# A change to a kernel

A Trainium2 kernel in Tile for eight cores. Each change is traced through the code before it is run; then its result is given, and at the end why.

## The inputs

From the reference program:

~~~python
D_MODEL = 2048
BATCH = 1
SEQ = 256
DEPTH = 2
CHUNK = 64
MIX_A = D_MODEL
MIX_B = D_MODEL
MIX = MIX_A + MIX_B
H_A = 8
DV_A = MIX_A // H_A
DK_A = DV_A // 2
QK_A = H_A * DK_A
H_B = 8
DB = MIX_B // H_B
CONV_W = 4
LRU_C = 8.0
EPS = 1e-6
SEG_SIZES = [2 * QK_A, MIX_A, MIX_A, MIX_A, H_A, H_A, MIX_B, MIX_B]
SPLIT_AT = [int(s) for s in np.cumsum(SEG_SIZES)[:-1]]
N_IN = int(sum(SEG_SIZES))
kernel_name = "hymba_style_mlstm_rglru_trunk"
_drawn_inputs = setup_float32
def setup_float32(seed: int = 0) -> dict:
    key = jax.random.key(0)
    ks = jax.random.split(key, 20)
    f32 = jnp.float32
    n = lambda k, shp: jax.random.normal(k, shp, f32)
    u_lam = jax.random.uniform(ks[13], (DEPTH, MIX_B), f32, 0.9, 0.999)
    s_lam = u_lam ** (1.0 / LRU_C)
    return {
        "x": n(ks[0], (BATCH, SEQ, D_MODEL)),
        "norm_g": 1.0 + 0.02 * n(ks[1], (DEPTH, D_MODEL)),
        "w_in": n(ks[2], (DEPTH, D_MODEL, N_IN)) * (D_MODEL ** -0.5),
        "i_bias": 0.1 * n(ks[3], (DEPTH, H_A)),
        "f_bias": jnp.linspace(3.0, 6.0, H_A, dtype=f32)[None, :] + 0.1 * n(ks[4], (DEPTH, H_A)),
        "qk_conv": n(ks[5], (DEPTH, CONV_W, 2 * QK_A)) * (CONV_W ** -0.5),
        "head_norm_g": 1.0 + 0.02 * n(ks[6], (DEPTH, MIX_A)),
        "lru_conv_w": n(ks[7], (DEPTH, CONV_W, MIX_B)) * (CONV_W ** -0.5),
        "lru_conv_b": 0.02 * n(ks[8], (DEPTH, MIX_B)),
        "w_a": n(ks[9], (DEPTH, H_B, DB, DB)) * (DB ** -0.5),
        "b_a": 0.02 * n(ks[10], (DEPTH, MIX_B)),
        "w_x": n(ks[11], (DEPTH, H_B, DB, DB)) * (DB ** -0.5),
        "b_x": 0.02 * n(ks[12], (DEPTH, MIX_B)),
        "lam": jnp.log(s_lam) - jnp.log1p(-s_lam),
        "w_out": n(ks[14], (DEPTH, MIX, D_MODEL)) * (MIX ** -0.5),
        "final_g": 1.0 + 0.02 * n(ks[15], (D_MODEL,)),
    }
def setup_float32(seed=0):
    import zlib
    import numpy as np
    out = dict(_drawn_inputs(seed))
    spreads = {}
    factors = {'i_bias': 27.637, 'head_norm_g': 4.782, 'b_a': 64.0, 'b_x': 39.946, 'final_g': 7.561}
    for name, (base, spread) in spreads.items():
        noise = np.random.default_rng([zlib.crc32(name.encode()), seed]).standard_normal(out[name].shape)
        drawn = base * np.exp(spread * noise) if base else spread * noise
        out[name] = __import__('jax').numpy.asarray(drawn.astype(out[name].dtype))
    for name, factor in factors.items():
        out[name] = (out[name] * factor).astype(out[name].dtype)
    return out
def setup_inputs():
    return {k: jnp.asarray(v).astype(jnp.bfloat16) for k, v in setup_float32(0).items()}
~~~

## The kernel

This version passes the check below.

~~~python
from concourse import mybir
import concourse.bass as bass
AF = mybir.ActivationFunctionType
ALU = mybir.AluOpType
F32 = mybir.dt.float32
BF = mybir.dt.bfloat16
AX = mybir.AxisListType
ET = mybir.EngineType
MESH = ("core_a", "core_b", "hbm")
EPS = 1e-6
QKSCALE = (128.0 ** -0.5) * 0.25
def input_shard_spec():
    return {
        "w_out": (None, None, MESH),
        "i_bias": (None, MESH),
        "f_bias": (None, MESH),
        "head_norm_g": (None, MESH),
        "lru_conv_w": (None, None, MESH),
        "lru_conv_b": (None, MESH),
        "w_a": (None, MESH, None, None),
        "b_a": (None, MESH),
        "w_x": (None, MESH, None, None),
        "b_x": (None, MESH),
        "lam": (None, MESH),
        "final_g": (MESH,),
    }
def kernel(tc, ins, outs):
    nc = tc.nc
    out = outs[0]
    w_in, w_out = ins["w_in"], ins["w_out"]
    x = ins["x"][0]
    V, A, G, T, S = nc.vector, nc.scalar, nc.gpsimd, nc.tensor, nc.sync
    from contextlib import ExitStack
    with ExitStack() as st:
        cp = st.enter_context(tc.sbuf_pool(name="cp", bufs=1))
        ps = st.enter_context(tc.psum_pool(name="ps", bufs=1))
        def tile(shape, dt, name):
            return cp.tile(shape, dt, name=name)
        def pproj(shape, dt=F32):
            return ps.tile(shape, dt, name="proj", tag="proj", bufs=4)
        def pmix(shape, dt=F32):
            return ps.tile(shape, dt, name="mix", tag="mix", bufs=4)
        st.enter_context(tc.manual_schedule(engines={ET.PE, ET.Activation, ET.SP, ET.DVE, ET.Pool}))
        def t4k():
            return cp.tile([128, 2048], BF, name="t4k", tag="t4k", bufs=3)
        onesb = tile([128, 128], BF, "onesb")
        V.memset(onesb[:], 1.0)
        xt = [t4k(), t4k()]
        def x_half(eng, tb, i):
            eng.dma_start(out=xt[tb][:, i * 1024:(i + 1) * 1024], in_=x[tb * 128:(tb + 1) * 128, i * 1024:(i + 1) * 1024])
        x_half(S, 0, 0)
        prow = tile([128, 128], BF, "prow")
        grow = tile([16, 128], BF, "grow")
        A.dma_start(out=grow[:], in_=ins["norm_g"][0].rearrange("(j p) -> j p", p=128))
        x_half(S, 0, 1)
        x_half(A, 1, 0)
        ident = tile([128, 128], F32, "ident")
        G.memset(ident[:], 0.0)
        G.affine_select(out=ident[:], in_=ident[:], compare_op=ALU.not_equal, fill=1.0,
                        base=0, pattern=[[-1, 128]], channel_multiplier=1)
        identb = tile([128, 128], BF, "identb")
        V.tensor_copy(identb[:], ident[:])
        pid = nc.sync.partition_id()
        pid_v = nc.vector.partition_id()
        rx, send = {}, {}
        for tb in range(2):
            for h in "ba":
                rx[h, 0, tb] = rx[h, 1, tb] = tile([128, 8, 2, 128], BF, f"rx{h}{tb}")
                for l in range(2):
                    send[h, l, tb] = tile([128, 2, 128], BF, f"tx{h}{l}{tb}")
            rx["x", 0, tb] = rx["x", 1, tb] = tile([128, 8, 260], BF, f"rxx{tb}")
            for l in range(2):
                send["x", l, tb] = tile([128, 260], BF, f"txx{l}{tb}")
        gmine = tile([128, 2, 2, 16], BF, "gmine")
        gsend = tile([128, 8, 2, 2, 2], BF, "gsend")
        gall = tile([128, 8, 2, 2, 2], BF, "gall")
        keys = [k for k in rx if k[0] != "x" or k[2] == 0] + [(h, l, 1) for l in range(2) for h in ("xl", "xh")] + ["g"]
        cc = st.enter_context(tc.collective(
            replica_groups=[list(range(8))],
            shared_outs=[rx[h, 0, tb][:] for h in "bax" for tb in range(2)] + [gall[:]], sems=len(keys)))
        sem = dict(zip(keys, cc.sems))
        def xhalves(t):
            return t.rearrange("p r c -> p (r c)").rearrange("p (i r c) -> p i r c", i=2, c=130)
        def gather(h, l, tb):
            lo, hi = {"xl": (0, 130), "xh": (130, 260)}.get(h, (0, 258))
            src, dst = send[h[0], l, tb][:], rx[h[0], l, tb][:]
            if h[0] == "x":
                src = src[:, lo:hi]
                dst = xhalves(dst)[:, lo // 130] if len(h) == 2 else dst[:, :, lo:hi]
            else:
                src = src.rearrange("p a b -> p (a b)")
                dst = dst.rearrange("p r a b -> p r (a b)")
            i32 = mybir.dt.int32
            inc = cc.remote_dma_broadcast_einops(dst.bitcast(i32), src.bitcast(i32), remote_sem=sem[h, l, tb], repeat="R p f -> S p R f")
            cc.wait_inc(sem[h, l, tb], inc, acquire=[dst])
        def gather_g():
            G.tensor_copy(gsend[:].rearrange("p s l j h -> p s (l j) h"), gmine[:].rearrange("p l j (h s) -> p s (l j) h", h=2))
            src, dst = gsend[:].rearrange("p s l j h -> p s (l j h)"), gall[:].rearrange("p r l j h -> p r (l j h)")
            i32 = mybir.dt.int32
            inc = cc.remote_dma_broadcast_einops(dst.bitcast(i32), src.bitcast(i32), remote_sem=sem["g"], rearrange="R P S F -> S P R F")
            cc.wait_inc(sem["g"], inc, acquire=[dst])
        wdma = []
        hold = []
        def sync_dep(d, on):
            tc.add_manual_dep(d.ins, on.ins.name, mybir.DependencyInfo(
                mybir.DependencyClass.Sync, mybir.DependencyReason.DATA), reason="pace")
        def load(dst, src, small=False):
            d = S.dma_start(out=dst, in_=src)
            if len(wdma) >= 3:
                sync_dep(d, wdma[-3])
            for h in hold:
                sync_dep(d, h)
            hold.clear()
            if not small:
                wdma.append(d)
        C_XB, C_CB, C_BA, C_BX, C_LAM, C_HG, C_QK, C_G1 = 0, 16, 20, 24, 28, 32, 36, 52
        NP = 54
        G.dma_start(out=prow[0:16, :], in_=ins["lru_conv_w"].rearrange("l k (s p) -> (l k s) p", p=128))
        for i, nm in enumerate(["lru_conv_b", "b_a", "b_x", "lam", "head_norm_g"]):
            G.dma_start(out=prow[16 + 4 * i:20 + 4 * i, :], in_=ins[nm].rearrange("l (s p) -> (l s) p", p=128))
        ifb = tile([1, 2, 2], BF, "ifb")
        for i, nm in enumerate(["i_bias", "f_bias"]):
            G.dma_start(out=ifb[:, i, :], in_=ins[nm].rearrange("(o l) c -> o (l c)", o=1))
        xs_tok = tile([128, 2, 256], BF, "xs_tok")
        fg = tile([128, 256], BF, "fg")
        W = {}
        def wload(dst, src, parts=2, which=None):
            n = dst.shape[1] // parts
            for i in which or range(parts):
                load(dst[:, i * n:(i + 1) * n], src[:, i * n:(i + 1) * n])
        def win_src(l, off, n):
            return w_in[l, :, bass.ds(pid * n + off, n)].rearrange("(j p) c -> p j c", p=128)
        def wslot(shape):
            return cp.tile(shape, BF, name="wbig", tag="wbig", bufs=10)
        for l in range(2):
            W["xb", l] = wslot([128, 16, 256])
            W["vg", l] = wslot([128, 16, 258])
            W["qk", l] = wslot([128, 16, 2, 128])
            for nm in ["o", "zb", "za", "ob", "oa"]:
                W[nm, l] = wslot([128, 16, 256])
            W["a", l] = tile([128, 2, 256], BF, f"wa{l}")
            W["x", l] = tile([128, 2, 256], BF, f"wx{l}")
        def load_vg(l, lo, hi, small=False):
            load(W["vg", l][:, lo:hi, 0:256], win_src(l, 2048, 256)[:, lo:hi], small)
        def load_group(nm, l):
            if nm == "ob":
                wo_src = w_out[l].rearrange("(j p) c -> p j c", p=128)
                wload(W[nm, l], wo_src[:, 16:32], 2 - l)
            elif nm == "ax":
                load(W["a", l][:], ins["w_a"][l, 0].rearrange("(k p) c -> p k c", p=128), True)
                load(W["x", l][:], ins["w_x"][l, 0].rearrange("(k p) c -> p k c", p=128), True)
            elif nm == "vg":
                for j in range(0, 16, 4):
                    load_vg(l, j, j + 4, j % 8 == 0)
            elif nm == "k":
                wload(W["qk", l][:, :, 1, :], win_src(l, 1024, 128))
            elif nm == "qo":
                for i in range(2):
                    wload(W["qk", l][:, :, 0, :], win_src(l, 0, 128), which=[i])
                    wload(W["o", l], win_src(l, 4096, 256), which=[i])
            else:
                wload(W[nm, l], win_src(l, {"xb": 8208, "zb": 10256, "za": 6144}[nm], 256), 1 if (nm, l) == ("za", 1) else 2)
        def xb0(i):
            load(W["xb", 0][:, 4 * i:4 * i + 4], win_src(0, 8208, 256)[:, 4 * i:4 * i + 4], i < 3)
        xb0(0)
        x_half(S, 1, 1)
        xb0(1)
        for l in range(2):
            S.dma_start(out=gmine[:, l], in_=w_in[l, bass.ds(pid * 256, 256), 8192:8208].rearrange("(j p) c -> p j c", p=128))
        xb0(2)
        xb0(3)
        S.dma_start(out=prow[36:52, :], in_=ins["qk_conv"].rearrange("l k (two c) -> (l k two) c", two=2)[:, bass.ds(pid * 128, 128)])
        S.dma_start(out=prow[52:54, :], in_=ins["norm_g"][1, bass.ds(pid * 256, 256)].rearrange("(j p) -> j p", p=128))
        for nm in ("vg", "ax", "k", "qo", "zb", "za", "ob"):
            load_group(nm, 0)
        def load_oa(l, lo, hi):
            load(W["oa", l][:, lo:hi], w_out[l].rearrange("(j p) c -> p j c", p=128)[:, lo:hi])
        load_oa(0, 0, 9)
        def xb1(lo, hi):
            load(W["xb", 1][:, lo:hi], win_src(1, 8208, 256)[:, lo:hi])
        U = tile([128, 128], F32, "U")
        G.memset(U[:], 1.0)
        G.affine_select(out=U[:], in_=U[:], compare_op=ALU.is_ge, fill=0.0,
                        base=0, pattern=[[1, 128]], channel_multiplier=-1)
        mask = tile([128, 128], F32, "mask")
        G.memset(mask[:], 0.0)
        G.affine_select(out=mask[:], in_=mask[:], compare_op=ALU.is_ge, fill=1e30,
                        base=0, pattern=[[1, 128]], channel_multiplier=-1)
        gather_g()
        ones = tile([128, 128], F32, "ones")
        V.memset(ones[:], 1.0)
        epsc = tile([128, 1], F32, "epsc")
        V.memset(epsc[:], EPS)
        onecol = tile([128, 1], BF, "onecol")
        V.memset(onecol[:], 1.0)
        mhalf = tile([128, 2], F32, "mhalf")
        V.memset(mhalf[:], -0.5)
        tiny = tile([128, 1], F32, "tiny")
        V.memset(tiny[:], 1e-37)
        lnq = tile([128, 1], F32, "lnq")
        V.memset(lnq[:], -1.3862943611198906)
        vext, xpad = [], []
        for l in range(2):
            ve = tile([128, 2, 257], BF, f"vext{l}")
            V.memset(ve[:, :, 256:257], 1.0)
            vext.append(ve)
            d = {}
            for nm in ("qk", "xb"):
                t = tile([128, 2, 260], BF, f"pad{nm}{l}")
                V.memset(t[:, :, 0:4], 0.0)
                d[nm] = t
            xpad.append(d)
        low = tile([128, 128], F32, "low")
        V.memset(low[:], -1e30)
        A.preload_act_table_set("natural_log_exp_and_others")
        pw = pmix([128, 128])
        def warm(n):
            for i in range(n):
                T.matmul(pw[:], onesb[:], onesb[:], start=True, stop=True)
        warm(22)
        gcol = tile([128, 16], F32, "gcol")
        pg = pmix([128, 16], BF)
        T.transpose(pg[:], grow[:], identb[0:16, 0:16])
        V.tensor_copy(gcol[:], pg[:])
        uT0 = [tile([128, 16, 128], BF, f"uT0{tb}") for tb in range(2)]
        ssq = tile([128, 2, 2], F32, "ssq0")
        ssx = tile([128, 2], F32, "ssx")
        def square_x(tb):
            junk = t4k()
            for i in range(2):
                A.activation(junk[:, i * 1024:(i + 1) * 1024], xt[tb][:, i * 1024:(i + 1) * 1024], AF.Square, accum_out=ssq[:, tb, i:i + 1])
        def sum_x(tb):
            V.tensor_add(ssx[:, tb:tb + 1], ssq[:, tb, 0:1], ssq[:, tb, 1:2])
            return ssx[:, tb:tb + 1]
        def load_x(tb, qs=range(4)):
            for q in qs:
                pt = (pproj, pmix)[tb]([128, 4, 128], BF)
                for jj in range(4):
                    j = q * 4 + jj
                    T.transpose(pt[:, jj, :], xt[tb][:, j * 128:(j + 1) * 128], identb[:])
                if (tb, q) == (1, 0):
                    for jj in range(4):
                        A.activation(uT0[tb][:, jj, :], pt[:, jj, :], AF.Copy, scale=gcol[:, jj:jj + 1])
                    continue
                V.tensor_tensor(uT0[tb][:, q * 4:q * 4 + 4, :], pt[:],
                                gcol[:, q * 4:q * 4 + 4].unsqueeze(2).to_broadcast([128, 4, 128]), op=ALU.mult)
        square_x(0)
        load_x(0)
        P = tile([128, NP], F32, "P")
        sp = tile([128, 4], F32, "sp")
        t4 = tile([128, 4], F32, "t4")
        sp4 = tile([128, 4], F32, "sp4")
        hb = tile([128, 8], F32, "hb")
        hg = tile([128, 4], F32, "hg")
        ifbf = tile([128, 2, 2], F32, "ifbf")
        def col(c):
            return P[:, c:c + 1]
        def params():
            pp = pmix([128, NP], BF)
            T.transpose(pp[:], prow[0:NP, :], identb[0:NP, 0:NP])
            V.tensor_copy(P[:], pp[:])
            pi = pmix([128, 4])
            T.matmul(pi[:], onesb[0:1, :], ifb[:].rearrange("o i l -> o (i l)"), start=True, stop=True)
            V.tensor_copy(ifbf[:], pi[:].rearrange("p (i l) -> p l i", i=2))
        def params_soft():
            lam = P[:, C_LAM:C_LAM + 4]
            V.scalar_tensor_tensor(t4[:], lam, -1.0, lam, op0=ALU.mult, op1=ALU.min)
            V.tensor_scalar(sp[:], lam, -1.0, 0.0, op0=ALU.mult, op1=ALU.max)
            V.tensor_scalar(hb[:], P[:, C_BA:C_BA + 8], 0.5, None, op0=ALU.mult)
            V.tensor_scalar(hg[:], P[:, C_HG:C_HG + 4], 0.5, None, op0=ALU.mult)
        def params_act():
            A.activation(t4[:], t4[:], AF.Exp)
            A.activation(t4[:], t4[:], AF.Ln, bias=1.0)
            A.preload_act_table_set("exp_and_others")
        def params_post():
            V.tensor_add(sp[:], sp[:], t4[:])
            V.tensor_scalar(sp4[:], sp[:], 4.0, None, op0=ALU.mult)
        x1h = tile([128, 2, 256], BF, "x1h")
        def tl(shape, dt, name, bufs=2):
            return cp.tile(shape, dt, name=name, tag=name, bufs=bufs)
        class Pair:
            def __init__(self, b0, b1):
                self.l, self.bs = b0.l, (b0, b1)
                self.pq = [None, None]
                self.pad = xpad[self.l]["qk"]
            def proj(self, i, lo, hi):
                if lo == 0:
                    self.pq[i] = pproj([128, 2, 128])
                for blk in self.bs:
                    for j in range(lo, hi):
                        T.matmul(self.pq[i][:, blk.tb, :], W["qk", self.l][:, j, i, :], blk.uT(j),
                                 start=j == 0 and blk.tb == 0, stop=j == 15 and blk.tb == 1)
            def padded(self, i):
                V.tensor_tensor(self.pad[:, i, 4:260], self.pq[i][:].rearrange("p b c -> p (b c)"),
                                rbs[self.l][:].rearrange("p b c -> p (b c)"), op=ALU.mult)
            def convq(self, k):
                if k == 0:
                    self.xq = tl([128, 256], F32, "xq")
                o = self.xq[:]
                src, w = self.pad[:, 0, 1 + k:257 + k], col(C_QK + 8 * self.l + 2 * k)
                if k == 0:
                    V.tensor_scalar(o, src, w, None, op0=ALU.mult)
                else:
                    V.scalar_tensor_tensor(o, src, w, o, op0=ALU.mult, op1=ALU.add)
            def convk(self):
                t = self.kt = tl([128, 4, 256], F32, "kt", 1)
                for k in range(4):
                    A.activation(t[:, k, :], self.pad[:, 1, 1 + k:257 + k], AF.Copy, scale=col(C_QK + 8 * self.l + 2 * k + 1))
                for a, b in ((0, 1), (2, 3), (0, 2)):
                    G.tensor_add(t[:, a, :], t[:, a, :], t[:, b, :])
                self.pc = t[:, 0, :]
            def act(self, i):
                if i == 1:
                    self.th = tl([128, 2, 256], F32, "thqk")
                A.activation(self.th[:, i, :], self.pc if i else self.xq[:], AF.Tanh, scale=0.5)
            def post(self, i):
                if i == 1:
                    self.qk = tl([128, 2, 256], BF, "qkT")
                V.scalar_tensor_tensor(self.qk[:, i, :], self.th[:, i, :], 1.0, self.pc if i else self.xq[:], op0=ALU.add, op1=ALU.mult)
                for blk in self.bs:
                    blk.qk = self.qk[:, :, blk.c0:blk.c1]
        rbs = [tile([128, 2, 128], F32, f"rb{l}") for l in range(2)]
        class Block:
            def __init__(self, l, tb, uT, prev=None):
                self.l, self.tb, self.uT, self.prev = l, tb, uT, prev
                self.c0, self.c1 = tb * 128, (tb + 1) * 128
                self.wd = 128 * (tb + 1)
            def proj(self, nm, ss=range(2), lo=0, hi=16):
                wt = W[nm, self.l]
                if 0 in ss and lo == 0:
                    self.pp = pproj([128, 2, 128])
                for s in ss:
                    for j in range(lo, hi):
                        w = wt[:, j, s, :] if len(wt.shape) == 4 else wt[:, j, s * 128:(s + 1) * 128]
                        T.matmul(self.pp[:, s, :], w, self.uT(j), start=j == 0, stop=j == 15)
            def projj(self, nm, lo, hi):
                wt = W[nm, self.l]
                if lo == 0:
                    self.pp = pproj([128, 2, 128])
                for j in range(lo, hi):
                    for s in range(2):
                        T.matmul(self.pp[:, s, :], wt[:, j, s * 128:(s + 1) * 128], self.uT(j), start=j == 0 and s == 0, stop=j == 15 and s == 1)
            def projh(self, nm, h):
                if h == 0:
                    self.pp = pproj([128, 2, 128])
                for j in range(h, 16, 2):
                    for s in range(2):
                        T.matmul(self.pp[:, s, :], W[nm, self.l][:, j, s * 128:(s + 1) * 128], self.uT(j),
                                 start=j == 0 and s == 0, stop=j == 15 and s == 1)
            def rms(self, ssum):
                ms = self.ms = tl([128, 1], F32, "ms")
                V.tensor_scalar(ms[:], ssum, 1.0 / 2048.0, EPS, op0=ALU.mult, op1=ALU.add)
                self.rc = tl([128, 1], F32, "rc")
                G.tensor_tensor(self.rc[:], ms[:], mhalf[:, 0:1], op=ALU.pow)
            def rms_post(self):
                self.hr = tl([128, 1], F32, "hr")
                V.tensor_scalar(self.hr[:], self.rc[:], 0.5, None, op0=ALU.mult)
                self.dg = tl([128, 2, 128], BF, "dg")
                V.tensor_scalar(self.dg[:, 0, :], ident[:], self.rc[:], None, op0=ALU.mult)
                V.scalar_tensor_tensor(self.dg[:, 1, :], ident[:], self.rc[:], self.dg[:, 0, :], op0=ALU.mult, op1=ALU.subtract)
            def rbc(self):
                prb = pmix([128, 128])
                for i in range(2):
                    T.matmul(prb[:], onesb[:], self.dg[:, i, :], start=i == 0, stop=i == 1)
                rb = rbs[self.l][:, self.tb]
                A.activation(rb, prb[:], AF.Copy)
                self.rb2 = rb.unsqueeze(1).to_broadcast([128, 2, 128])
            def pad(self, nm):
                V.tensor_tensor(xpad[self.l][nm][:, :, 4 + self.c0:4 + self.c1], self.pp[:], self.rb2, op=ALU.mult)
            def convb(self, ks=range(4)):
                l, c0, pad = self.l, self.c0, xpad[self.l]["xb"]
                if 0 in ks:
                    self.xc = tl([128, 2, 128], BF, "xc")
                    self.xa = tl([128, 2, 128], F32, "xa")
                xc, xa = self.xc, self.xa
                for k in ks:
                    for s in range(2):
                        src, w = pad[:, s, c0 + 1 + k:c0 + 129 + k], col(C_XB + 8 * l + 2 * k + s)
                        if k == 0:
                            V.tensor_scalar(xa[:, s, :], src, w, col(C_CB + 2 * l + s), op0=ALU.mult, op1=ALU.add)
                        else:
                            V.scalar_tensor_tensor((xc if k == 3 else xa)[:, s, :], src, w, xa[:, s, :], op0=ALU.mult, op1=ALU.add)
            def gates(self):
                self.gates_mm()
                self.gates_act()
            def gates_mm(self):
                l, xc = self.l, self.xc
                self.pg = []
                for wt in (W["a", l], W["x", l]):
                    pg = pmix([128, 2, 128])
                    self.pg.append(pg)
                    for s in range(2):
                        for k in range(2):
                            T.matmul(pg[:, s, :], wt[:, k, s * 128:(s + 1) * 128], xc[:, k, :], start=k == 0, stop=k == 1)
            def gates_act(self):
                l = self.l
                self.tr = tl([128, 2, 128], F32, "tr")
                self.ti = tl([128, 2, 128], F32, "ti")
                for pg, t, b0 in ((self.pg[0], self.tr, 0), (self.pg[1], self.ti, 4)):
                    for s in range(2):
                        A.activation(t[:, s, :], pg[:, s, :], AF.Tanh, scale=0.5, bias=hb[:, b0 + 2 * l + s:b0 + 2 * l + s + 1])
            def gates_b(self):
                aa = self.aa = tl([128, 2, 128], F32, "aa")
                tq = self.tq = tl([128, 2, 128], F32, "tq")
                tr = self.tr
                for s in range(2):
                    V.tensor_scalar(tr[:, s, :], tr[:, s, :], 1.0, sp4[:, 2 * self.l + s:2 * self.l + s + 1], op0=ALU.add, op1=ALU.mult)
                A.activation(aa[:], tr[:], AF.Exp, scale=-1.0)
                A.activation(tq[:], tr[:], AF.Tanh)
            def gates_post(self):
                ti, aa, tq, xc = self.ti, self.aa, self.tq, self.xc
                a2 = self.a2 = tl([128, 2, 128], F32, "a2")
                G.tensor_mul(ti[:], ti[:], xc[:])
                G.tensor_add(ti[:], ti[:], xc[:])
                V.tensor_mul(a2[:], aa[:], aa[:])
                V.scalar_tensor_tensor(a2[:], a2[:], 1.0, tq[:], op0=ALU.add, op1=ALU.mult)
            def lru_ln(self):
                A.activation(self.a2[:], self.a2[:], AF.Ln, bias=tiny[:])
            def lru_exp(self):
                A.activation(self.a2[:], self.a2[:], AF.Exp, scale=0.5, bias=lnq[:])
                G.tensor_mul(self.ti[:], self.ti[:], self.a2[:])
            def scan(self, ss=range(2)):
                if 0 in ss:
                    self.hB = tl([128, 2, 128], F32, "hB")
                for s in ss:
                    init = 0.0 if self.tb == 0 else self.prev.hB[:, s, 127:128]
                    V.tensor_tensor_scan(self.hB[:, s, :], self.aa[:, s, :], self.ti[:, s, :], init, op0=ALU.mult, op1=ALU.add)
            def gatecols(self):
                l = self.l
                wt = W["vg", l][:].rearrange("p (r j) c -> p r j c", j=2)
                V.tensor_copy(wt[:, :, :, 256:258], gall[:, :, l])
            def vg(self, g2, lo=0, hi=16):
                l = self.l
                if lo == 0:
                    self.pv = pproj([128, 258])
                pv = self.pv
                for j in range(lo, hi):
                    T.matmul(pv[:], self.uT(j), W["vg", l][:, j, :], start=j == 0, stop=j == 15)
            def vg_post(self, g2):
                self.v_out()
                self.g_out(g2)
            def v_out(self):
                A.activation(vext[self.l][:, self.tb, 0:256], self.pv[:, 0:256], AF.Copy, scale=self.rc[:])
            def g_out(self, g2):
                l, pv = self.l, self.pv
                V.scalar_tensor_tensor(g2[:, :, self.tb], pv[:, 256:258], self.rc[:], ifbf[:, l, :], op0=ALU.mult, op1=ALU.add)
            def rmat(self, g2, lf):
                tb = self.tb
                ul = tl([128, 128], F32, "ul")
                R = self.R = tl([128, 129], F32, "R")
                V.tensor_scalar(ul[:], U[:, 0:128], lf[:, tb:tb + 1], None, op0=ALU.mult)
                V.tensor_scalar(R[:, 128:129], lf[:, tb:tb + 1], -1.0, None, op0=ALU.mult)
                yield
                V.scalar_tensor_tensor(R[:, 0:128], ident[:], g2[:, 0, tb:tb + 1], ul[:], op0=ALU.mult, op1=ALU.subtract)
                yield
            def decay(self):
                self.pa = pmix([128, 129])
                T.matmul(self.pa[:], ones[:], self.R[:], start=True, stop=True)
            def decay_post(self):
                tb, prev, pa = self.tb, self.prev, self.pa
                PT = self.PT = tl([128, 256], F32, "PT")
                mbc = self.mbc = tl([128, 129], F32, "mbc")
                j2 = tl([128, 128], F32, "j2")
                V.tensor_tensor_reduce(j2[:], pa[:, 0:128], ident[:], 1.0, 0.0, ALU.mult, ALU.add, mbc[:, 128:129])
                init = 0.0
                if tb == 1:
                    sh = tl([128, 2], F32, "sh")
                    V.tensor_scalar(sh[:], prev.mbc[:, 127:129], prev.ntot[:], None, op0=ALU.subtract)
                    init = sh[:, 0:1]
                else:
                    self.ntot = tl([128, 1], F32, "ntot")
                    V.tensor_copy(self.ntot[:], pa[:, 128:129])
                yield
                V.tensor_tensor_scan(mbc[:, 0:128], low[:], pa[:, 0:128], init, op0=ALU.max, op1=ALU.max)
                yield
                E = self.E = tl([128, 128], F32, "E")
                V.scalar_tensor_tensor(E[:], mbc[:, 0:128], mbc[:, 128:129], mask[:], op0=ALU.subtract, op1=ALU.max)
                yield
                if tb == 1:
                    A.activation(PT[:, 128:256], mbc[:, 0:128], AF.Exp, scale=-1.0, bias=sh[:, 1:2])
                A.activation(PT[:, 0:128], E[:], AF.Exp, scale=-1.0)
                yield
            def floor(self, i2):
                em = self.em = tl([128, 1], F32, "em")
                j2 = tl([128, 128], F32, "j2")
                V.tensor_tensor_reduce(j2[:], self.E[:], ident[:], -2.0, 0.0, ALU.mult, ALU.add, em[:])
                yield
                V.tensor_scalar(em[:], em[:], i2[:, self.tb:self.tb + 1], 87.0, op0=ALU.add, op1=ALU.min)
                A.activation(em[:], em[:], AF.Exp)
                yield
            def score(self):
                wd = self.wd
                pS = pmix([128, 256])
                T.matmul(pS[:, 0:128], self.qk[:, 1, :], self.qk[:, 0, :], start=True, stop=True)
                if self.tb == 1:
                    T.matmul(pS[:, 128:256], self.prev.qk[:, 1, :], self.qk[:, 0, :], start=True, stop=True)
                self.pS = pS
            def score_post(self):
                wd, pS = self.wd, self.pS
                self.sc = tl([128, 256], BF, "sc")
                V.scalar_tensor_tensor(self.sc[:, 0:wd], pS[:, 0:wd], QKSCALE, self.PT[:, 0:wd], op0=ALU.mult, op1=ALU.mult)
            def ogate(self, lo=0, hi=16):
                if lo == 0:
                    self.po = pproj([128, 256])
                for j in range(lo, hi):
                    T.matmul(self.po[:], self.uT(j), W["o", self.l][:, j, :], start=j == 0, stop=j == 15)
            def ogate_post(self):
                self.to = tl([128, 256], F32, "to")
                A.activation(self.to[:], self.po[:], AF.Tanh, scale=self.hr[:])
            def numer(self):
                l, tb = self.l, self.tb
                pn = pmix([128, 257])
                if tb == 1:
                    T.matmul(pn[:], self.sc[:, 128:256], vext[l][:, 0, :], start=True, stop=False)
                T.matmul(pn[:], self.sc[:, 0:128], vext[l][:, tb, :], start=tb == 0, stop=True)
                self.pn = pn
            def numer_post(self):
                pn = self.pn
                hh = self.hh = tl([128, 256], F32, "hh")
                V.scalar_tensor_tensor(hh[:], self.to[:], 1.0, pn[:, 0:256], op0=ALU.add, op1=ALU.mult)
                yield
                bs = tl([128, 6], F32, "bs")
                V.bn_stats(bs[:], hh[:])
                yield
                d2 = tl([128, 1], F32, "d2")
                V.tensor_scalar(d2[:], pn[:, 256:257], pn[:, 256:257], self.em[:], op0=ALU.mult, op1=ALU.max)
                mv = self.mv = tl([128, 2], F32, "mv")
                V.bn_aggr(mv[:], bs[:])
                V.tensor_scalar(d2[:], d2[:], 4.0 * EPS, None, op0=ALU.mult)
                yield
                V.tensor_scalar(d2[:], mv[:, 1:2], d2[:], self.ms[:], op0=ALU.add, op1=ALU.mult)
                rs = self.rs = tl([128, 1], F32, "rs")
                G.tensor_tensor(rs[:], d2[:], mhalf[:, 0:1], op=ALU.pow)
                yield
            def za(self, lo=0, hi=16):
                if lo == 0:
                    self.pz = pproj([128, 256])
                for j in range(lo, hi):
                    T.matmul(self.pz[:], self.uT(j), W["za", self.l][:, j, :], start=j == 0, stop=j == 15)
            def za_act(self):
                self.ta = tl([128, 256], F32, "ta")
                A.activation(self.ta[:], self.pz[:], AF.Tanh, scale=self.hr[:])
            def za_post(self):
                self.zp = tl([128, 256], F32, "zp")
                V.scalar_tensor_tensor(self.zp[:], self.ta[:], 1.0, self.pz[:], op0=ALU.add, op1=ALU.mult)
            def hz(self):
                self.ya = tl([128, 256], BF, "ya")
                V.scalar_tensor_tensor(self.ya[:], self.hh[:], self.mv[:, 0:1], self.zp[:], op0=ALU.subtract, op1=ALU.mult)
            def ya_mul(self):
                V.tensor_scalar(self.ya[:], self.ya[:], self.rs[:], None, op0=ALU.mult)
            def ya_send(self):
                l, tb = self.l, self.tb
                pt = [pmix([128, 128], BF) for s in range(2)]
                for s in range(2):
                    T.transpose(pt[s][:], self.ya[:, s * 128:(s + 1) * 128], identb[:])
                sd = send["a", l, tb]
                A.activation(sd[:, 0, :], pt[0][:], AF.Copy, scale=hg[:, 2 * l:2 * l + 1])
                d = V.tensor_scalar(sd[:, 1, :], pt[1][:], hg[:, 2 * l + 1:2 * l + 2], None, op0=ALU.mult)
                gather("a", l, tb)
                return d
            def zgate(self, h):
                zz = self.zz = tl([128, 2, 128], BF, "zz" + h)
                V.tensor_tensor(zz[:], self.pp[:], self.rb2, op=ALU.mult)
            def zgate_act(self, h):
                zz = self.zz
                tz = self.tz = tl([128, 2, 128], BF, "tz" + h)
                A.activation(tz[:], zz[:], AF.Tanh, scale=0.5)
            def branch(self, h):
                val = self.hB
                zz, tz = self.zz, self.tz
                zv = tl([128, 2, 128], BF, "zv" + h)
                V.tensor_mul(zv[:], zz[:], val[:])
                yield
                d = V.scalar_tensor_tensor(send[h, self.l, self.tb][:], tz[:], 1.0, zv[:], op0=ALU.add, op1=ALU.mult)
                gather(h, self.l, self.tb)
                yield d
        def logf(g2):
            af = tl([128, 2], F32, "af")
            f = g2[:, 1, :]
            V.scalar_tensor_tensor(af[:], f, -1.0, f, op0=ALU.mult, op1=ALU.min)
            return af
        def logs(af):
            A.preload_act_table_set("natural_log_exp_and_others")
            A.activation(af[:], af[:], AF.Exp)
            A.activation(af[:], af[:], AF.Ln, bias=1.0)
        def logf_post(g2, af):
            lf = tl([128, 2], F32, "lf")
            V.scalar_tensor_tensor(lf[:], g2[:, 1, :], 0.0, af[:], op0=ALU.min, op1=ALU.subtract)
            i2 = tl([128, 2], F32, "i2")
            V.tensor_scalar(i2[:], g2[:, 0, :], -2.0, None, op0=ALU.mult)
            return lf, i2
        def ksrc(l, tb):
            return [(W["o" + h, l], 2 * R + s, rx[h, l, tb][:, R, s, :]) for h in ("ba", "ab")[tb] for R in range(8) for s in range(2)]
        def out0_res(tb):
            po = [pproj([128, 128]) for s in range(2)]
            for s in range(2):
                T.matmul(po[s][:], xs_tok[:, tb, s * 128:(s + 1) * 128], identb[:], start=True, stop=False)
            return po
        def out0_mm(po, tb, lo, hi, ss=range(2)):
            ks = ksrc(0, tb)
            for s in ss:
                for i in range(lo, hi):
                    w, j, y = ks[i]
                    T.matmul(po[s][:], w[:, j, s * 128:(s + 1) * 128], y, start=False, stop=i == 31)
        sqs = [tile([128, 2, 128], BF, f"sq{tb}") for tb in range(2)]
        def out0_post(po, tb, ss=range(2)):
            c0, c1 = tb * 128, (tb + 1) * 128
            sd = send["x", 0, tb]
            for s in ss:
                o = s * (128, 130)[tb]
                A.activation(sqs[tb][:, s, :], po[s][:], AF.Square)
                V.tensor_scalar(sd[:, o:o + 128], po[s][:], col(C_G1 + s), None, op0=ALU.mult)
            for s in ss:
                A.activation(x1h[:, s, c0:c1], po[s][:], AF.Copy)
        def out0_send(tb, ss=range(2)):
            sd = send["x", 0, tb]
            pss = pmix([128, 1])
            for s in ss:
                T.matmul(pss[:], sqs[tb][:, s, :], onecol[:], start=s == ss[0], stop=s == ss[-1])
            o = 256 if tb == 0 else 130 * ss[0] + 128
            d = V.tensor_copy(sd[:, o:o + 2].bitcast(F32), pss[:])
            gather("x" if tb == 0 else ("xl", "xh")[ss[0]], 0, tb)
            return d
        def sumsq(l, tb):
            t = tile([128, 1], F32, f"ss{l}{tb}")
            rv = rx["x", l, tb][:]
            v = xhalves(rv)[:, :, :, 128:130].rearrange("p i r c -> p (i r) c") if tb == 1 else rv[:, :, 256:258]
            V.tensor_reduce(t[:], v.bitcast(F32).rearrange("p r b -> p b r"), axis=AX.X, op=ALU.add)
            return t
        def fin_mm(tb, c0, n, pf=None, lo=0, hi=32):
            if pf is None:
                pf = pproj([128, n])
                first = True
                for s in range(c0 // 128, (c0 + n) // 128):
                    o = s * 128 - c0
                    T.matmul(pf[:, o:o + 128], x1h[:, s, tb * 128:(tb + 1) * 128], identb[:], start=first, stop=False)
                    first = False
            for i, (w, j, y) in list(enumerate(ksrc(1, tb)))[lo:hi]:
                T.matmul(pf[:], y, w[:, j, c0:c0 + n], start=False, stop=i == 31)
            return pf
        def fin_post(pf, tb, c0, n, acc, o=0):
            sd = send["x", 1, tb]
            sj = tl([128, n], BF, f"sj{n}")
            A.activation(sj[:], pf[:], AF.Square, accum_out=acc)
            return V.tensor_mul(sd[:, o:o + n], pf[:], fg[:, c0:c0 + n])
        def fin_half(pf, i):
            sd = send["x", 1, 1]
            return fin_post(pf, 1, i * 128, 128, sd[:, 130 * i + 128:130 * i + 130].bitcast(F32), 130 * i)
        def fin_norm(tb):
            t = sumsq(1, tb)
            rf = tile([128, 1], F32, f"rf{tb}")
            A.activation(rf[:], t[:], AF.Abs_reciprocal_sqrt, scale=1.0 / 2048.0, bias=epsc[:])
            return rf
        def fin_out(tb, rf, parts, engs):
            of = t4k()
            rv = rx["x", 1, tb][:]
            c = 0
            for i, m in enumerate(parts):
                cols = slice(c * 256, (c + m) * 256)
                o = of[:, cols].rearrange("p (r c) -> p r c", c=256)
                if tb == 0:
                    V.tensor_scalar(o, rv[:, c:c + m, 0:256], rf[:], None, op0=ALU.mult)
                else:
                    src = xhalves(rv)[:, :, c:c + m, 0:128].rearrange("p i r c -> p r i c")
                    V.tensor_scalar(o.rearrange("p r (i c) -> p r i c", i=2), src, rf[:], None, op0=ALU.mult)
                engs[i % len(engs)].dma_start(out=out[0, tb * 128:(tb + 1) * 128, cols], in_=of[:, cols])
                c += m
        def back(b0, b1, g2, after, fill):
            af = logf(g2)
            qk = Pair(b0, b1)
            qk.proj(1, 0, 8)
            b0.gates_post()
            b1.gates()
            qk.proj(1, 8, 16)
            b1.gates_b()
            logs(af)
            qk.padded(1)
            qk.convk()
            b1.gates_post()
            b0.lru_ln()
            b1.lru_ln()
            lf, i2 = logf_post(g2, af)
            r0, r1 = b0.rmat(g2, lf), b1.rmat(g2, lf)
            next(r0)
            next(r0)
            next(r1)
            b0.lru_exp()
            b1.lru_exp()
            qk.proj(0, 0, 8)
            b0.ogate(0, 8)
            b1.ogate(0, 8)
            qk.proj(0, 8, 16)
            qk.padded(0)
            next(r1)
            qk.convq(0)
            b0.ogate(8, 16)
            b0.decay()
            b1.decay()
            d0, d1 = b0.decay_post(), b1.decay_post()
            A.preload_act_table_set("exp_and_others")
            qk.act(1)
            qk.convq(1)
            next(d0)
            next(d0)
            qk.convq(2)
            next(d0)
            qk.convq(3)
            qk.act(0)
            next(d0)
            b1.ogate(8, 16)
            next(d1)
            next(d1)
            qk.post(1)
            next(d1)
            next(d1)
            qk.post(0)
            b0.ogate_post()
            b1.ogate_post()
            b0.projj("zb", 0, 16)
            b1.projj("zb", 0, 5)
            b0.score()
            b1.score()
            b0.scan()
            b0.score_post()
            b0.zgate("b")
            b0.zgate_act("b")
            b1.score_post()
            f0, f1 = b0.floor(i2), b1.floor(i2)
            for f in (f0, f1, f0, f1):
                next(f)
            b1.projj("zb", 5, 10)
            b0.numer()
            b0.za()
            b0.za_act()
            n0, br = b0.numer_post(), b0.branch("b")
            for step in (n0, n0, n0, br, n0):
                next(step)
            after("b", 0, next(br))
            b0.za_post()
            b1.numer()
            n1 = b1.numer_post()
            next(n1)
            b0.hz()
            next(n1)
            b0.ya_mul()
            next(n1)
            b1.za()
            b1.za_act()
            b1.projj("zb", 10, 12)
            next(n1)
            after("a", 0, b0.ya_send())
            b1.za_post()
            b1.hz()
            b1.ya_mul()
            b1.scan([0])
            b1.projj("zb", 12, 16)
            fill(0)
            after("a", 1, b1.ya_send())
            b1.scan([1])
            b1.zgate("b")
            b1.zgate_act("b")
            fill(1)
            br = b1.branch("b")
            next(br)
            after("b", 1, next(br))
        A0 = Block(0, 0, lambda j: uT0[0][:, j, :])
        A1 = Block(0, 1, lambda j: uT0[1][:, j, :], A0)
        g20 = tile([128, 2, 2], F32, "g20")
        load_x(1, [0, 1])
        A0.projj("xb", 0, 4)
        A0.rms(sum_x(0))
        load_x(1, [2, 3])
        square_x(1)
        A1.projj("xb", 0, 4)
        A0.projj("xb", 4, 8)
        A1.projj("xb", 4, 8)
        A1.rms(sum_x(1))
        A0.rms_post()
        A0.projj("xb", 8, 12)
        A1.projj("xb", 8, 12)
        params()
        params_soft()
        A0.gatecols()
        A0.projj("xb", 12, 16)
        A1.projj("xb", 12, 16)
        A1.rms_post()
        for tb in range(2):
            V.tensor_copy(xs_tok[:, tb, :], xt[tb][:, bass.ds(pid_v * 256, 256)])
        A0.rbc()
        A0.pad("xb")
        A0.vg(g20, 0, 4)
        A1.rbc()
        params_act()
        A0.convb()
        A1.vg(g20, 0, 4)
        A1.pad("xb")
        A1.convb()
        params_post()
        for i in range(1, 4):
            A0.vg(g20, 4 * i, 4 * i + 4)
            if i < 3:
                A1.vg(g20, 4 * i, 4 * i + 4)
        A0.vg_post(g20)
        A0.gates()
        A1.vg(g20, 12, 16)
        A1.vg_post(g20)
        A0.gates_b()
        def after0(h, tb, d):
            hold.append(d)
            if (h, tb) == ("b", 0):
                load_oa(0, 9, 14)
            elif (h, tb) == ("a", 0):
                load_oa(0, 14, 16)
                xb1(0, 1)
            elif (h, tb) == ("a", 1):
                xb1(1, 2)
            else:
                xb1(2, 7)
        po0 = []
        def fill0(part):
            if part == 0:
                po0.extend(out0_res(0))
                out0_mm(po0, 0, 0, 16, [0])
                out0_mm(po0, 0, 0, 4, [1])
            else:
                out0_mm(po0, 0, 4, 16, [1])
        def u1(tb):
            if tb == 1:
                return lambda j: xhalves(rx["x", 0, tb][:])[:, j % 2, j // 2, 0:128]
            return lambda j: rx["x", 0, tb][:, j // 2, (j % 2) * 128:(j % 2 + 1) * 128]
        B0 = Block(1, 0, u1(0))
        B1 = Block(1, 1, u1(1), B0)
        back(A0, A1, g20, after0, fill0)
        out0_mm(po0, 0, 16, 28)
        out0_mm(po0, 0, 28, 32)
        out0_post(po0, 0)
        po1 = out0_res(1)
        out0_mm(po1, 1, 0, 4)
        hold.append(out0_send(0))
        xb1(7, 12)
        xb1(12, 16)
        B0.gatecols()
        out0_mm(po1, 1, 4, 32, [0])
        out0_post(po1, 1, [0])
        out0_mm(po1, 1, 4, 12, [1])
        hold.append(out0_send(1, [0]))
        out0_mm(po1, 1, 12, 32, [1])
        out0_post(po1, 1, [1])
        g21 = tile([128, 2, 2], F32, "g21")
        B0.projj("xb", 0, 4)
        hold.append(out0_send(1, [1]))
        load_vg(1, 0, 4)
        load_vg(1, 4, 8)
        load_vg(1, 8, 16)
        for nm in ("ax", "k", "qo", "zb", "za", "ob"):
            load_group(nm, 1)
        load_oa(1, 0, 7)
        B0.rms(sumsq(0, 0)[:])
        B0.rms_post()
        B0.projj("xb", 4, 16)
        B1.projh("xb", 0)
        B0.rbc()
        B0.pad("xb")
        B1.projh("xb", 1)
        B1.rms(sumsq(0, 1)[:])
        B0.convb(range(0, 2))
        B1.rms_post()
        B0.convb(range(2, 4))
        B0.vg(g21, 0, 8)
        B1.vg(g21, 0, 8)
        B1.rbc()
        B1.pad("xb")
        B1.convb()
        B0.vg(g21, 8, 16)
        B0.vg_post(g21)
        B0.gates()
        B1.vg(g21, 8, 16)
        B1.v_out()
        B0.gates_b()
        B1.g_out(g21)
        pf0 = []
        def fill1(part):
            if part == 0:
                pf0.append(fin_mm(0, 0, 256, None, 0, 10))
            else:
                fin_mm(0, 0, 256, pf0[0], 10, 16)
        def after1(h, tb, d):
            hold.append(d)
            if (h, tb) == ("b", 0):
                load_oa(1, 7, 12)
            elif (h, tb) == ("a", 0):
                load_oa(1, 12, 16)
            elif (h, tb) == ("a", 1):
                load(fg[:], ins["final_g"][:].partition_broadcast(128))
        back(B0, B1, g21, after1, fill1)
        A.preload_act_table_set("abs_reciprocal_sqrt_and_small")
        sd = send["x", 1, 0]
        fin_post(fin_mm(0, 0, 256, pf0[0], 16, 32), 0, 0, 256, sd[:, 256:258].bitcast(F32))
        gather("x", 1, 0)
        pfa = fin_mm(1, 0, 128, None, 0, 16)
        pfb = fin_mm(1, 128, 128, None, 0, 16)
        fin_half(fin_mm(1, 0, 128, pfa, 16, 32), 0)
        gather("xl", 1, 1)
        rf0 = fin_norm(0)
        fin_half(fin_mm(1, 128, 128, pfb, 16, 32), 1)
        gather("xh", 1, 1)
        fin_out(0, rf0, (4, 4), [S])
        fin_out(1, fin_norm(1), (2, 2, 2, 2), [S, A])
~~~

## The check

Each version is built for the chip and then run in the instruction-level simulator with its race detector on. The run must end, and the outputs must be finite and agree with the reference within bounds. A version can fail by a data race, a semaphore race, a deadlock, NaN or inf, wrong values, a read of memory that it has not written, or a refusal by the build. The simulator fills memory that was never written with NaN and refuses most reads of bytes that still belong to an earlier tile. Tile gives a tile its slot at its first write; tiles of one tag take their slots in the order in which the code first writes them, while other ready work may be reordered; a deadlock over slots is found when the kernel is built. The race detector takes semaphore waits and drains, with what follows from them, as order. Queue order serves between TensorE's matmuls and transposes, except in the row-tile case below; on another engine it does not order a compute instruction's write after an earlier compute instruction's read, whatever the distance. It also counts as data races, when nothing orders them, two engines on one PSUM bank and 32-partition quadrant, reads included; two matmuls from different row tiles of one tiling mode into one bank and quadrant; and two Pool instructions in which different Q7 cores both read or both write the same 16 partitions, the cores being counted from each operand's start partition. A wait on an engine's compute instruction covers its earlier compute instructions. Most reads of SBUF or PSUM bytes last written under another tensor's name are refused, padding included.

## Change 1, to the kernel above

~~~diff
--- before.py
+++ after.py
@@ -8,6 +8,7 @@
 ET = mybir.EngineType
 MESH = ("core_a", "core_b", "hbm")
 EPS = 1e-6
+HW = 132
 QKSCALE = (128.0 ** -0.5) * 0.25
 def input_shard_spec():
     return {
@@ -68,9 +69,9 @@
                 rx[h, 0, tb] = rx[h, 1, tb] = tile([128, 8, 2, 128], BF, f"rx{h}{tb}")
                 for l in range(2):
                     send[h, l, tb] = tile([128, 2, 128], BF, f"tx{h}{l}{tb}")
-            rx["x", 0, tb] = rx["x", 1, tb] = tile([128, 8, 260], BF, f"rxx{tb}")
+            rx["x", 0, tb] = rx["x", 1, tb] = tile([128, 8, 2 * HW], BF, f"rxx{tb}")
             for l in range(2):
-                send["x", l, tb] = tile([128, 260], BF, f"txx{l}{tb}")
+                send["x", l, tb] = tile([128, 2 * HW], BF, f"txx{l}{tb}")
         gmine = tile([128, 2, 2, 16], BF, "gmine")
         gsend = tile([128, 8, 2, 2, 2], BF, "gsend")
         gall = tile([128, 8, 2, 2, 2], BF, "gall")
@@ -80,13 +81,13 @@
             shared_outs=[rx[h, 0, tb][:] for h in "bax" for tb in range(2)] + [gall[:]], sems=len(keys)))
         sem = dict(zip(keys, cc.sems))
         def xhalves(t):
-            return t.rearrange("p r c -> p (r c)").rearrange("p (i r c) -> p i r c", i=2, c=130)
+            return t.rearrange("p r c -> p (r c)").rearrange("p (i r c) -> p i r c", i=2, c=HW)
         def gather(h, l, tb):
-            lo, hi = {"xl": (0, 130), "xh": (130, 260)}.get(h, (0, 258))
+            lo, hi = {"xl": (0, HW), "xh": (HW, 2 * HW)}.get(h, (0, 258))
             src, dst = send[h[0], l, tb][:], rx[h[0], l, tb][:]
             if h[0] == "x":
                 src = src[:, lo:hi]
-                dst = xhalves(dst)[:, lo // 130] if len(h) == 2 else dst[:, :, lo:hi]
+                dst = xhalves(dst)[:, lo // HW] if len(h) == 2 else dst[:, :, lo:hi]
             else:
                 src = src.rearrange("p a b -> p (a b)")
                 dst = dst.rearrange("p r a b -> p r (a b)")
@@ -195,6 +196,10 @@
         V.memset(onecol[:], 1.0)
         mhalf = tile([128, 2], F32, "mhalf")
         V.memset(mhalf[:], -0.5)
+        for i in range(2):
+            V.memset(send["x", 0, 1][:, i * HW + 130:(i + 1) * HW], 0.0)
+        V.memset(send["x", 0, 0][:, 258:2 * HW], 0.0)
+        V.memset(send["x", 1, 0][:, 258:2 * HW], 0.0)
         tiny = tile([128, 1], F32, "tiny")
         V.memset(tiny[:], 1e-37)
         lnq = tile([128, 1], F32, "lnq")
@@ -607,7 +612,7 @@
             c0, c1 = tb * 128, (tb + 1) * 128
             sd = send["x", 0, tb]
             for s in ss:
-                o = s * (128, 130)[tb]
+                o = s * (128, HW)[tb]
                 A.activation(sqs[tb][:, s, :], po[s][:], AF.Square)
                 V.tensor_scalar(sd[:, o:o + 128], po[s][:], col(C_G1 + s), None, op0=ALU.mult)
             for s in ss:
@@ -617,24 +622,23 @@
             pss = pmix([128, 1])
             for s in ss:
                 T.matmul(pss[:], sqs[tb][:, s, :], onecol[:], start=s == ss[0], stop=s == ss[-1])
-            o = 256 if tb == 0 else 130 * ss[0] + 128
+            o = 256 if tb == 0 else HW * ss[0] + 128
             d = V.tensor_copy(sd[:, o:o + 2].bitcast(F32), pss[:])
             gather("x" if tb == 0 else ("xl", "xh")[ss[0]], 0, tb)
             return d
         def sumsq(l, tb):
             t = tile([128, 1], F32, f"ss{l}{tb}")
             rv = rx["x", l, tb][:]
-            v = xhalves(rv)[:, :, :, 128:130].rearrange("p i r c -> p (i r) c") if tb == 1 else rv[:, :, 256:258]
-            V.tensor_reduce(t[:], v.bitcast(F32).rearrange("p r b -> p b r"), axis=AX.X, op=ALU.add)
+            v = xhalves(rv)[:, :, :, 128:130 + 2 * l].rearrange("p i r c -> p (i r) c") if tb == 1 else rv[:, :, 256:258]
+            V.tensor_reduce(t[:], v.bitcast(F32), axis=AX.XY, op=ALU.add)
             return t
-        def fin_mm(tb, c0, n, pf=None, lo=0, hi=32):
+        def fin_mm(tb, c0, n, pf=None, lo=0, hi=32, pool=pproj):
             if pf is None:
-                pf = pproj([128, n])
-                first = True
-                for s in range(c0 // 128, (c0 + n) // 128):
-                    o = s * 128 - c0
-                    T.matmul(pf[:, o:o + 128], x1h[:, s, tb * 128:(tb + 1) * 128], identb[:], start=first, stop=False)
-                    first = False
+                pf = pool([128, n])
+                for s in range(c0 // 128, (c0 + n + 127) // 128):
+                    a, b = max(c0, s * 128), min(c0 + n, s * 128 + 128)
+                    T.matmul(pf[:, a - c0:b - c0], x1h[:, s, tb * 128:(tb + 1) * 128], identb[:, a - s * 128:b - s * 128],
+                             start=a == c0, stop=False)
             for i, (w, j, y) in list(enumerate(ksrc(1, tb)))[lo:hi]:
                 T.matmul(pf[:], y, w[:, j, c0:c0 + n], start=False, stop=i == 31)
             return pf
@@ -643,9 +647,13 @@
             sj = tl([128, n], BF, f"sj{n}")
             A.activation(sj[:], pf[:], AF.Square, accum_out=acc)
             return V.tensor_mul(sd[:, o:o + n], pf[:], fg[:, c0:c0 + n])
-        def fin_half(pf, i):
+        CUT = ((0, 96, pproj), (96, 32, pmix))
+        def fin_half(pfs, i):
             sd = send["x", 1, 1]
-            return fin_post(pf, 1, i * 128, 128, sd[:, 130 * i + 128:130 * i + 130].bitcast(F32), 130 * i)
+            for k, (c, n, pool) in enumerate(CUT):
+                pf = fin_mm(1, i * 128 + c, n, pfs[k], 16, 32)
+                o = HW * i + 128 + 2 * k
+                fin_post(pf, 1, i * 128 + c, n, sd[:, o:o + 2].bitcast(F32), HW * i + c)
         def fin_norm(tb):
             t = sumsq(1, tb)
             rf = tile([128, 1], F32, f"rf{tb}")
@@ -897,12 +905,11 @@
         sd = send["x", 1, 0]
         fin_post(fin_mm(0, 0, 256, pf0[0], 16, 32), 0, 0, 256, sd[:, 256:258].bitcast(F32))
         gather("x", 1, 0)
-        pfa = fin_mm(1, 0, 128, None, 0, 16)
-        pfb = fin_mm(1, 128, 128, None, 0, 16)
-        fin_half(fin_mm(1, 0, 128, pfa, 16, 32), 0)
+        pfs = [[fin_mm(1, i * 128 + c, n, None, 0, 16, pool) for c, n, pool in CUT] for i in range(2)]
+        fin_half(pfs[0], 0)
         gather("xl", 1, 1)
         rf0 = fin_norm(0)
-        fin_half(fin_mm(1, 128, 128, pfb, 16, 32), 1)
+        fin_half(pfs[1], 1)
         gather("xh", 1, 1)
         fin_out(0, rf0, (4, 4), [S])
         fin_out(1, fin_norm(1), (2, 2, 2, 2), [S, A])
~~~

### Trace

1. The hunks, in order.
 - `HW = 132`: a new constant, the width of one half record in bf16.
 - `rxx{tb}` becomes [128, 8, 264] and `txx{l}{tb}` [128, 264].
 - `xhalves` and `gather` use 132: "xl" is 0:132, "xh" is 132:264, and "x" stays 0:258.
 - New DVE memsets cover the tails of `send["x",0,1]`, `send["x",0,0]` and `send["x",1,0]`.
 - `out0_post` and `out0_send` offsets move from 130 to 132.
 - `sumsq` reads 128:130 for layer 0 and 128:132 for layer 1, and reduces with `AX.XY`.
 - `fin_mm` takes a `pool` and handles column ranges that are not multiples of 128.
 - `CUT` and `fin_half` split each 128-column half into 96 columns (tag `proj`) and 32 columns (tag `mix`), with tags `sj96` and `sj32`.
 - The tail builds `pfs`, four accumulators, in place of `pfa` and `pfb`.

2. `xhalves`: "p (r c)" has 8*264 = 2112 elements, and "(i r c)" with i=2, c=132 gives r = 8, since 2*8*132 = 2112. Half 1 starts at element 1056. In `gather`, `lo // HW` is 0 for "xl" and 132//132 = 1 for "xh". Source is [128,132], destination [128,8,132]; as int32 both are 66 wide, and 264-byte rows keep 4-byte alignment. For "x", 258 columns become 129 words in rows of 132 words. The three shapes agree.

3. Does a send read unwritten bytes?
 - Layer 0, tb=1, s=0: `V.tensor_scalar(sd[:, o:o + 128]...` writes 0:128, `V.tensor_copy(sd[:, o:o + 2].bitcast(F32), pss[:])` writes 128:130, and the memset with i=0 writes 130:132.
 - s=1: 132:260, then o = 132+128 = 260 gives 260:262, and the memset with i=1 writes 262:264. Both halves are full.
 - tb=0, either layer: the send covers 0:258; data fills 0:256 and the sum 256:258. The memset 258:264 is never sent.
 - Layer 1, tb=1 has no memset, so `fin_half` must fill it. i=0: k=0 writes 0:96 and word 128:130; k=1 writes 96:128 and word 130:132. i=1: 132:228, 260:262, 228:260, 262:264. All 264 columns are written before their own gather.

 The memsets touch columns that no later DVE instruction rewrites, and the tiles have their own names. A memset of two bf16 columns in SBUF is an ordinary DVE write. Closed.

4. Do the readers see the new layout? `u1(1)` reads `xhalves(...)[:, j % 2, j // 2, 0:128]`, inside the 128 data columns. `fin_out` for tb=1 reads 0:128 of each half, for tb=0 0:256. `sumsq` for tb=0 reads 256:258. In the tb=0 receive tile, columns 258:264 of each row are neither received nor read.

5. `sumsq` operands. Layer 0, tb=1: [128,2,8,2], strides 1056 and 132; since 8*132 = 1056, "(i r)" merges to 16 steps of 132. As fp32 it is [128,16,1] with step 66 words, starting at byte 256. Layer 1: [128,16,4] becomes [128,16,2], so 32 partial sums. `axis=AX.XY` folds both free dimensions to one value per partition, and `t` is [128,1]. For tb=0 the input is [128,8,1]. Could the missing rearrange leave an axis unreduced? X alone would leave r; XY takes both. The sum is the same set of squares: layer 1 has 8 cores times 2 halves times 2 cuts. The enum member and the builder's shape test are not printed; XY over two free dimensions into [128,1] is the natural form.

6. `fin_mm` identity loop, with real numbers.
 - (0,96): range(0, 223//128 = 1), s=0, a=0, b=96; output 0:96, `identb[:, 0:96]`, start True.
 - (96,32): range(0, 255//128 = 1), a=96, b=128; output 0:32, `identb[:, 96:128]`, start True.
 - (128,96): range(1, 351//128 = 2), s=1, a=128, b=224; `identb[:, 0:96]`, start True.
 - (224,32): range(1, 383//128 = 2), a=224, b=256; `identb[:, 96:128]`, start True.
 - (0,256), tb=0: s=0 start True on 0:128, s=1 a=128 start False on 128:256, as the removed `first` did.

 The product is x1h's transpose restricted to the chosen columns, so the residual lands on the right outputs. The later matmuls use `w[:, j, c0:c0 + n]` with the same c0 and n, and i=31 stops each group.

7. PSUM. Could two open groups share a bank, so that one start clears the other's bits? The Trainium skill's PSUM page makes a starting matmul clear bits over the whole bank in its quadrants. Each tile is padded to a bank, and the pool has 4 `proj` plus 4 `mix` slots, 8 banks. `pfs` takes two of each, so each group has its own bank. A [128,96] fp32 output is 384 bytes and a [128,32] output 128 bytes.

8. Slots at the tail. The `proj` tiles before `pfs` are b0's and b1's `pp` and `pz`, then `pf0`. The `za` and `zgate` readers precede the tail in program order, and `pf0` is read by `fin_post` before `pfs` is first written. The last `mix` tiles are b1's `pn` and the `pt` pairs of `ya_send`; `numer_post` and the sends all stand earlier in the code. No new tile needs a reader that is queued behind itself. `sj96` and `sj32` are used twice each with two slots. No cycle.

9. `fin_post` operands. ACT squares `pf` with the accumulator into `sd[:, o:o+2]` as fp32 at byte offsets 256, 260, 520 and 524, all multiples of 4. DVE multiplies `pf` with `fg[:, c0:c0+n]` into `sd` at HW*i+c: one PSUM input, one SBUF input. ACT and DVE both read one bank; Tile's bank tracking inside one tensor serializes the pair. ACT and DVE write disjoint columns of `sd`. `fin_half` returning None affects nothing, since both callers discard it.

10. Remote ordering. "xl" of layer 1 overwrites the receive tile of layer 0 on every peer. A core reaches it only after matmuls 16:32, which for tb=1 are the "b" slices from all cores. Each core's "b" send for tb=1 follows B1's last projection, `zb` 12:16, through `zgate`, and that followed `sumsq(0, 1)`. The wider bytes 128:132 have no other layer 0 reader. Keys, semaphore counts and waits are unchanged: one gather per key and layer.

11. SBUF, in bytes with 32-byte padding: `wbig` 82560, `t4k` 12288, b/a receive and send tiles 20480, `rxx` 8448, `txx` 2176, `uT0` 8192, gate weights 4096, pads, `vext` and `rbs` 8384, making 146624. Other single tiles add about 8.5 KB, rotating tiles about 50.1 KB, and the `sj` tags 1536, near 206.8 KB in total. The SBUF page of the Trainium skill leaves about 208 KiB, 212992 bytes. The change adds about 128 bytes. It fits.

12. Weighing: no step left a fault. The riskiest new access is the read of 128:132 in layer 1, together with the sends of 132 columns. It closes on `o = HW * i + 128 + 2 * k`, which fills both words, and on the memsets `i * HW + 130:(i + 1) * HW` for layer 0. The remaining doubt is how the builder takes `AX.XY` into [128,1]. The forecast is a pass.

Verdict before the run: it passes the check (chance of passing: 90 in 100).

### Result

The version passed the check.

## Why change 1 passed

A near version read memory that it had not written, or went out of bounds:

~~~text
concourse.bass_interp.WorkerFailure: Worker process crashed during simulation: 1 (exit code 1), 2 (exit code 1), 3 (exit code 1), 4 (exit code 1), 5 (exit code 1), 6 (exit code 1), 7 (exit code 1), 8 (exit code 1)
Worker 1 raised RuntimeError: Attempt to read data for sbuf tensor txx01_139 (id: 29) accessed memory that's partially uninitialized
(The other workers' errors are in this exception's `raised`, and on stderr.)
~~~

From that version to this one:

~~~diff
--- before.py
+++ after.py
@@ -197,4 +197,8 @@
         mhalf = tile([128, 2], F32, "mhalf")
         V.memset(mhalf[:], -0.5)
+        for i in range(2):
+            V.memset(send["x", 0, 1][:, i * HW + 130:(i + 1) * HW], 0.0)
+        V.memset(send["x", 0, 0][:, 258:2 * HW], 0.0)
+        V.memset(send["x", 1, 0][:, 258:2 * HW], 0.0)
         tiny = tile([128, 1], F32, "tiny")
         V.memset(tiny[:], 1e-37)
~~~

The place most easily broken is the widened layer 0 send. `gather("xl", 0, 1)` and `gather("xh", 0, 1)` now push 132 columns of `send["x", 0, 1]`, yet `out0_post` writes 128 data columns per half and `out0_send` writes one fp32 word, columns 128:130. Columns 130:132 and 262:264 have no producer except `V.memset(send["x", 0, 1][:, i * HW + 130:(i + 1) * HW], 0.0)`.

The near version differs only by the memset block, and its message names `txx01_139` as partially uninitialized. By the name pattern `f"txx{l}{tb}"` that is layer 0, tb=1: exactly this tile. The rule, from the check and the message, is that a send reads every byte of its source, so padding must be written too, although the layer 0 `sumsq` reads only 128:130.

The other two memsets fill 258:264 of the tb=0 tiles. `gather("x", ...)` sends 0:258, so the printed code never reads those columns, and the message does not name those tiles.

Layer 1, tb=1 needs no memset: `o = HW * i + 128 + 2 * k` gives 128, 130, 260 and 262, so the accumulators fill both words of each half. The four open accumulators hold two `proj` and two `mix` slots, each padded to its own bank, so no start flag clears another group's bits.

On a chip. No chip run of this version is shown, and a pass in the simulator leaves that open.

The trace in hindsight. The forecast was right. Step 3 decided it: it counted every sent column of the layer 0 and layer 1 tiles and named the memsets as the writers of 130:132 and 262:264, which is what the near version's failure confirms.

Recounted and agreeing: 2*8*132 = 2112, the second half at 1056, the four `fin_mm` ranges, the accumulator bytes 256, 260, 520 and 524, and 32 partial sums.

Step 5's acceptance of `AX.XY` into [128,1] was a guess about the builder, and the result settles it. Step 9 rested on Tile's bank tracking for the two readers of `pf`; the pass agrees with it. Step 11's rotating total was only approximate; the build settles that it fits.

To carry over. When a gathered record is widened for one layer, check for every tile sent through the same slice that each added column has a writer before the send, even where the receiver ignores those columns.
